# A change to a kernel

A Trainium2 kernel in Tile for eight cores. Each change is traced through the code before it is run; then its result is given, and at the end why.

## The inputs

From the reference program:

~~~python
D_MODEL = 2048
BATCH = 1
SEQ = 1024
DEPTH = 1
CHUNK = 64
D_MIX = D_MODEL
RMS_EPS = 1e-6
RWKV_WIDTH = D_MIX // 2
RWKV_HEAD = 64
RWKV_HEADS = RWKV_WIDTH // RWKV_HEAD
DECAY_RANK = max(32, int(round(1.8 * RWKV_WIDTH ** 0.5 / 32)) * 32)
ICLR_RANK = max(32, int(round(1.8 * RWKV_WIDTH ** 0.5 / 32)) * 32)
GATE_RANK = max(32, int(round(0.6 * RWKV_WIDTH ** 0.8 / 32)) * 32)
RWKV_GN_EPS = 64e-5
RWKV_IN = 3 * RWKV_WIDTH + DECAY_RANK + ICLR_RANK + GATE_RANK
ATTN_WIDTH = D_MIX - RWKV_WIDTH
ATTN_HEAD_DIM = 64
ATTN_HEADS = ATTN_WIDTH // ATTN_HEAD_DIM
ATTN_KV_HEADS = max(1, ATTN_HEADS // 8)
WINDOW = 128
WINDOW_CHUNKS = WINDOW // CHUNK
ATTN_IN = ATTN_WIDTH + 2 * ATTN_KV_HEADS * ATTN_HEAD_DIM
IN_TOTAL = RWKV_IN + ATTN_IN
N_GROUPS = 4
EXPERTS_PER_GROUP = 8
N_EXPERTS = N_GROUPS * EXPERTS_PER_GROUP
TOP_K = 2
EXPERT_HIDDEN = D_MODEL // 4
MOE_BLOCK = 128
kernel_name = 'hybrid_rwkv7_swa_sink_hier_moe'
~~~

The reference program's inputs, by name, type and shape, before any split over the cores:

~~~text
x: bfloat16 [1, 1024, 2048]
norm_mix_g: bfloat16 [1, 2048]
w_in: bfloat16 [1, 2048, 4640]
shift_mu: bfloat16 [1, 3360]
w0: bfloat16 [1, 1024]
w_lora_up: bfloat16 [1, 64, 1024]
a0: bfloat16 [1, 1024]
a_lora_up: bfloat16 [1, 64, 1024]
g_lora_up: bfloat16 [1, 160, 1024]
k_k: bfloat16 [1, 1024]
k_a: bfloat16 [1, 1024]
r_k: bfloat16 [1, 16, 64]
ln_x_g: bfloat16 [1, 1024]
ln_x_b: bfloat16 [1, 1024]
attn_sinks: bfloat16 [1, 16]
w_out: bfloat16 [1, 2048, 2048]
norm_ffn_g: bfloat16 [1, 2048]
router_group_w: bfloat16 [1, 2048, 4]
router_group_b: bfloat16 [1, 4]
router_expert_w: bfloat16 [1, 4, 2048, 8]
router_expert_b: bfloat16 [1, 4, 8]
expert_w_gate: bfloat16 [1, 32, 2048, 512]
expert_w_up: bfloat16 [1, 32, 2048, 512]
expert_w_down: bfloat16 [1, 32, 512, 2048]
norm_final_g: bfloat16 [2048]
~~~

## The kernel

This version passes the check below. Parts that the changes do not touch are left out, as marked.

~~~python
import numpy as np
import concourse.bass as bass
from concourse import mybir
DT = mybir.dt
F32, F32R, BF, F16 = DT.float32, DT.float32r, DT.bfloat16, DT.float16
ALU = mybir.AluOpType
ACT = mybir.ActivationFunctionType
AX = mybir.AxisListType
ALL8 = [list(range(8))]
KB = 1024
EC = 0.6065306597126334
CAP = 112
def input_shard_spec():
    ax = ("core_a", "core_b", "hbm")
    return {
        "expert_w_gate": (None, ax, None, None),
        "expert_w_up": (None, ax, None, None),
        "expert_w_down": (None, ax, None, None),
    }
def _consts():
    c = {}
    i = np.arange(128)
    same = (i[:, None] // 64) == (i[None, :] // 64)
# ... lines 24 to 32 left out
    c["IOTA"] = np.tile(i.astype(np.float32)[None, :], (128, 1))
# ... lines 34 to 43 left out
def _attn_bias():
    b = np.zeros((8, 128, 2, 128), np.float32)
    qi = np.arange(64)[:, None]
    kj = np.arange(128)[None, :]
    dist = np.abs(qi + 64 - kj).astype(np.float32)
    for p in range(8):
        for h in range(2):
            s = np.float32(2.0 ** (-8.0 * (2 * p + h + 1) / 16))
            b[p, h * 64:(h + 1) * 64, 0] = -s * dist
            b[p, h * 64:(h + 1) * 64, 1] = -s * dist
            b[p, h * 64:(h + 1) * 64, 1, :64] = -1e30
    return b
def kernel(tc, ins, outs):
    _build(tc, ins, outs[0])
def _build(tc, ins, out, dbg=None):
# ... lines 59 to 65 left out
    with tc.sbuf_pool(name="arena", bufs=1) as ar, tc.psum_pool(name="ps", bufs=1) as pp:
        used = {}
        def T(name, off, shape, dt):
            return ar.tile(shape, dt, name=name, offset=int(off))
        def PS(shape, dt=F32):
            return pp.tile(shape, dt, name="bank", tag="bank", bufs=5)
        def PU(shape, dt=F32):
            return pp.tile(shape, dt, name="ubank", tag="ubank", bufs=3)
        def dump(name, ap):
            if dbg and name in dbg:
                nc.gpsimd.dma_start(dbg[name], ap)
        R0, R1, R2 = 0, 48 * KB, 112 * KB
# ... lines 78 to 81 left out
        def C(n):
            o, w = coff[n]
            return cst[:, o:o + w]
        NV = 64
# ... lines 86 to 105 left out
        GS, GK, GR, GV, GQ = range(5)
        SH = [(0, 3072, 8), (32, 3136, 8), (64, 3200, 20), (96, 4384, 16), (112, 4512, 16)]
        def ld_x(i):
            nc.sync.dma_start(xt[i][:], x[i * 128:(i + 1) * 128, :])
        def ld_w(i, base):
            nc.sync.dma_start(wb[i][:], w_in[:, :, bass.ds(pid * 128 + base, 128)])
# ... lines 112 to 126 left out
        VN = {"gmix": 0, "gffn": 16}
        def lv(name, col, src, n=1):
            VN[name] = col
            nc.sync.dma_start(vec_b[:, col:col + n], src)
        def slc(nm, base):
            return ins[nm][0, bass.ds(pid * 128 + base, 128)].rearrange("(p o) -> p o", o=1)
# ... lines 133 to 147 left out
        DER = col
# ... lines 149 to 157 left out
        def V(n, w=1):
            return vec[:, VN[n]:VN[n] + w]
        junk = T("junk", R1 + 32 * KB, [128, 2048], F32)
        ssm = T("ssm", P7 + 32, [128, 1], F32)
        ssg = T("ssg", P7, [128, 8, 1], F32)
# ... lines 163 to 170 left out
        rst = smallt[:, 8:16]
        xT = [T("xT%d" % h, R1 + h * 32 * KB, [128, 16, 512], F32R) for h in range(2)]
        ev = [0]
        def xpose(i):
            for k4 in range(4):
                pt = PS([128, 4, 128])
                for k in range(4):
                    kk_ = k4 * 4 + k
                    nc.tensor.matmul(pt[:, k, :], lhsT=xt[i][:, kk_ * 128:(kk_ + 1) * 128], rhs=identb[:], start=True, stop=True)
                dst = xT[i // 4][:, k4 * 4:k4 * 4 + 4, (i % 4) * 128:(i % 4 + 1) * 128]
                (nc.vector.tensor_copy if ev[0] % 2 else nc.scalar.copy)(dst, pt[:])
                ev[0] += 1
        nc.vector.tensor_copy(vec[:, 0:16], vec_b[:, 0:16])
        gmx = vec[:, 0:16].rearrange("p (k o) -> p k o", o=1).to_broadcast([128, 16, 128])
        def conv(g, eng):
            if eng == "v":
                nc.vector.tensor_tensor(wr[g][:], wb[g][:], gmx, op=ALU.mult)
            else:
                for k in range(16):
                    nc.scalar.activation(wr[g][:, k, :], wb[g][:, k, :], ACT.Copy, scale=vec[:, k:k + 1])
        ZH = 2080
        zb = [R0, R1 + 22016]
        z = [[T("z%d_%d" % (g, h), zb[h] + g * ZH, [128, 513], F32) for g in range(4)] for h in range(2)]
        zq = [T("zq%d" % h, zb[h] + 4 * ZH, [128, 512], F32R) for h in range(2)]
        def stage1(g, h, between=None):
            pz = PS([128, 512])
            for k in range(16):
                nc.tensor.matmul(pz[:], lhsT=wr[g][:, k, :], rhs=xT[h][:, k, :], start=(k == 0), stop=(k == 15))
            if between:
                between()
            dst = zq[h][:] if g == GQ else z[h][g][:, 1:513]
            nc.vector.tensor_tensor(dst, pz[:], rstd_bc[:, h * 512:(h + 1) * 512], op=ALU.mult)
            if g != GQ:
                if h == 0:
                    nc.gpsimd.memset(z[0][g][:, 0:1], 0.0)
                else:
                    nc.gpsimd.tensor_copy(z[1][g][:, 0:1], z[0][g][:, 512:513])
        def c3(ap):
            return ap.rearrange("p (c t) -> p c t", t=64)
        def mix(g, h, o):
            nm = {GS: "mus", GK: "muk", GR: "mur", GV: "muv"}[g]
            nc.scalar.activation(o[:], z[h][g][:, 1:513], ACT.Copy, scale=V(nm + "_c"))
            if g == GV:
                t = tmp(h, 6, "mvt")
                nc.gpsimd.tensor_scalar(t[:], z[h][g][:, 0:512], V(nm), None, op0=ALU.mult)
                nc.gpsimd.tensor_tensor(o[:], o[:], t[:], op=ALU.add)
            else:
                nc.vector.scalar_tensor_tensor(o[:], z[h][g][:, 0:512], V(nm), o[:], op0=ALU.mult, op1=ALU.add)
        agd = []
        for h in range(2):
            agd.append([nc.dram_tensor("%s_d%d" % (n, h), [r, 512], F32) for n, r in (("wd", 64), ("ad", 64), ("gd", 160), ("kv", 256))])
# ... lines 222 to 236 left out
        TB = [R1, R1 + 32 * KB]
        def tmp(h, i, nm, dt=F32, shape=(128, 512)):
            return T("%s%d" % (nm, h), TB[h] + i * 2048, list(shape), dt)
        gt = rstd_bc
        bv = T("bv", R0, [128, 1024], F32)
        pc = T("pc", P7 + 1024, [128, 16], F32)
        LB = [R0 + 12 * KB, R0 + 30 * KB]
        Bb = [T("Bb%d" % h, LB[h], [128, 8, 128], F32R) for h in range(2)]
        Kb = [T("Kb%d" % h, LB[h] + 4 * KB, [128, 8, 128], F32R) for h in range(2)]
        AR = [T("AR%d" % h, LB[h] + 8 * KB, [128, 8, 192], F32R) for h in range(2)]
        Vb = [T("Vb%d" % h, LB[h] + 14 * KB, [128, 8, 128], F32R) for h in range(2)]
        TMP = [None, None]
        def pre_mix(h):
            D = {}
            TMP[h] = D
            for g, i, nm in ((GK, 0, "mk"), (GR, 1, "mr"), (GV, 2, "mv")):
                D[nm] = tmp(h, i, nm)
                mix(g, h, D[nm])
        def pre_kk(h):
            D = TMP[h]
# ... lines 257 to 267 left out
        def pre_ld(h):
            D = TMP[h]
            D["wa"] = wa = tmp(h, 3, "wa", F32R)
            D["gg"] = gg = tmp(h, 4, "gg", F32R, (80, 2, 512))
            nc.sync.dma_start(wa[0:64, :].bitcast(F32), agd[h][0][:, :])
            nc.sync.dma_start(wa[64:128, :].bitcast(F32), agd[h][1][:, :])
            nc.sync.dma_start(gg[:].bitcast(F32), agd[h][2][:, :].rearrange("(h q) f -> q h f", q=80))
        def pre_lora(h):
            D = TMP[h]
            cs = slice(h * 512, (h + 1) * 512)
            wa, gg = D["wa"], D["gg"]
            sgw, sga = tmp(h, 6, "sgw"), tmp(h, 7, "sga")
# ... lines 280 to 290 left out
            PI = tmp(h, 3, "PI")
# ... lines 292 to 296 left out
            nc.vector.tensor_scalar(sga[:], sga[:], 0.5, 0.5, op0=ALU.mult, op1=ALU.add)
            nc.scalar.copy(gt[:, cs], pb[:])
            nc.gpsimd.tensor_copy(pc[:, h * 8:h * 8 + 8], Pf[:, :, 64])
            k2, t1 = tmp(h, 4, "k2"), tmp(h, 5, "t1")
# ... lines 301 to 304 left out
        def pre_zero(h):
            for tl in (Bb[h], Kb[h], AR[h], Vb[h]):
                nc.gpsimd.memset(tl[0:64, :, 64:128].bitcast(F32), 0.0)
                nc.gpsimd.memset(tl[64:128, :, 0:64].bitcast(F32), 0.0)
        def pre_lay(h):
            D = TMP[h]
            Pf = D["Pf"]
            for e in range(2):
                q = slice(e * 64, e * 64 + 64)
                nc.vector.scalar_tensor_tensor(AR[h][q, :, q], c3(D["kq"][q]), -1.0, Pf[q, :, 0:64], op0=ALU.mult, op1=ALU.mult)
                nc.vector.tensor_tensor(Kb[h][q, :, q], c3(D["k2"][q]), c3(D["PI"][q]), op=ALU.mult)
                nc.scalar.copy(Vb[h][q, :, q], c3(D["mv"][q]))
            nc.vector.tensor_tensor(AR[h][:, :, 128:192], c3(D["mr"][:]), Pf[:, :, 1:65], op=ALU.mult)
            for e in range(2):
                q = slice(e * 64, e * 64 + 64)
                nc.vector.tensor_tensor(Bb[h][q, :, q], c3(D["t1"][q]), c3(D["PI"][q]), op=ALU.mult)
        def pre_bonus(h):
            D = TMP[h]
            cs = slice(h * 512, (h + 1) * 512)
            rk = tmp(h, 6, "rk", F32R)
            nc.gpsimd.tensor_tensor(rk[:], D["mr"][:], D["k2"][:], op=ALU.mult)
            pb = PS([128, 512])
            nc.tensor.matmul(pb[:], lhsT=headk[:], rhs=rk[:], start=True, stop=True)
            nc.vector.tensor_tensor(bv[:, cs], pb[:], D["mv"][:], op=ALU.mult)
        rmask = T("rmask", P7 + 1536, [128, 512], F32)
        nc.gpsimd.memset(rmask[:], 1.0)
        nc.gpsimd.memset(c3(rmask[:])[:, :, 0:1], 0.0)
        msk = T("msk", R2 + 54 * KB + 256, [128, 512], F16)
        PR = P7 + 4096
        grw = T("grw", PR, [128, 16, 36], F32)
        rwb = T("rwb", PR + 2304, [128, 16, 36], BF)
        rbb = T("rbb", PR + 3456, [128, 36], BF)
        rb32 = T("rb32", PR + 3552, [128, 36], F32)
        partial = nc.dram_tensor("partial", [1152, 2048], BF)
        zrow = T("zrow", P7, [128, 1, 512], BF)
        def side_load():
            nc.sync.dma_start(rwb[:, :, 0:4], ins["router_group_w"][0].rearrange("(k p) g -> p k g", p=128))
            for g in range(4):
                nc.sync.dma_start(rwb[:, :, 4 + 8 * g:12 + 8 * g], ins["router_expert_w"][0, g].rearrange("(k p) e -> p k e", p=128))
            nc.sync.dma_start(rbb[:, 0:4], ins["router_group_b"][0:1, :].to_broadcast([128, 4]))
            nc.sync.dma_start(rbb[:, 4:36], ins["router_expert_b"][0].rearrange("(o g) e -> o (g e)", o=1).to_broadcast([128, 32]))
            nc.gpsimd.memset(zrow[:], 0.0)
            for i in range(9):
                nc.sync.dma_start(partial[i * 128:(i + 1) * 128, :].rearrange("p (a b) -> p a b", b=512), zrow[:].to_broadcast([128, 4, 512]))
        def side_prep():
            nc.gpsimd.tensor_tensor(grw[:], rwb[:], vec[:, 16:32].rearrange("p (k o) -> p k o", o=1).to_broadcast([128, 16, 36]), op=ALU.mult)
            nc.gpsimd.tensor_copy(rb32[:], rbb[:])
        xpose(0)
# ... lines 353 to 356 left out
        def rstd_rows():
            nc.scalar.activation(rst, ssg[:].rearrange("p r c -> p (r c)"), ACT.Sqrt, bias=epst, scale=1.0 / 2048)
            nc.vector.reciprocal(rst, rst)
            for h in range(2):
                dg = T("dg%d" % h, R1 + (40 + 2 * h) * KB, [128, 4, 128], F32)
                pb = PS([128, 512])
                nc.vector.tensor_tensor(dg[:], C("ident").rearrange("p (o t) -> p o t", o=1).to_broadcast([128, 4, 128]),
                                        rst[:, h * 4:h * 4 + 4].rearrange("p (r o) -> p r o", o=1).to_broadcast([128, 4, 128]), op=ALU.mult)
                nc.tensor.matmul(pb[:], lhsT=C("ONES"), rhs=dg[:].rearrange("p r t -> p (r t)"), start=True, stop=True)
                nc.vector.tensor_copy(rstd_bc[:, h * 512:(h + 1) * 512], pb[:])
# ... lines 367 to 369 left out
        def derive(name, src, s1, s2, op0, op1):
            nonlocal DER
            VN[name] = DER
            DER += 1
            nc.vector.tensor_scalar(V(name), V(src), s1, s2, op0=op0, op1=op1)
# ... lines 375 to 392 left out
        nc.vector.tensor_copy(EIr[:, 64:192], C("ident"))
        ident16 = T("ident16", P7 + 1152, [128, 128], F16)
        nc.vector.tensor_copy(ident16[:], C("ident"))
        nc.vector.tensor_copy(vec[:, 16:32], vec_b[:, 16:32])
# ... lines 397 to 401 left out
        xpose(7)
        stage1(GQ, 0)
        pre_zero(0)
        pre_mix(0)
        pre_ld(0)
        stage1(GS, 1)
        shared(1)
        pre_kk(0)
        stage1(GK, 1)
        pre_lora(0)
        stage1(GR, 1)
        pre_lay(0)
        stage1(GV, 1)
        pre_bonus(0)
        stage1(GQ, 1)
        def pre1():
            pre_zero(1)
            pre_mix(1)
            pre_ld(1)
            yield
            yield
            pre_kk(1)
            yield
            yield
            pre_lora(1)
            yield
            yield
            pre_lay(1)
            yield
            yield
            pre_bonus(1)
            yield
        w_out = ins["w_out"][0].rearrange("(k p) c -> p k c", p=128)
        wo = [T("wo_r", R1 + 32 * KB, [128, 8, 2048], BF), T("wo_a", R1, [128, 8, 2048], BF)]
        yall = [T("yall%d" % a, R2 + (50 - 2 * a) * KB, [128, 8, 128], F16) for a in range(2)]
        send = [T("send0", R0 + 26 * KB, [128, 8, 128], F16), T("send1", R2 + 52 * KB, [128, 8, 128], F16)]
        def attention():
            qb = T("qb", R1, [128, 16, 128], F32R)
            kp = T("kp", R1 + 8 * KB, [128, 1088], F32R)
            vp32 = T("vp32", R1 + 8 * KB + 4352, [128, 1024], F32R)
            vp = T("vp", R1 + 12 * KB + 4352, [128, 1088], F16)
            bia = T("bia", R1 + 19 * KB, [128, 2, 128], F32)
            sc = T("sc", R1 + 32 * KB, [128, 16, 128], F32)
            p16 = T("p16", R1 + 40 * KB, [128, 16, 128], F16)
            pT = T("pT", R1 + 44 * KB, [128, 16, 128], F16)
            vw = T("vw", R1 + 48 * KB, [128, 16, 128], F16)
            st = T("st", R1 + 52 * KB, [128, 4, 16], F32)
            kvh = pid // 4
            for hh in range(2):
                q = slice(hh * 64, hh * 64 + 64)
                for t in range(2):
                    src = agd[t][3][:, :].rearrange("(j q) f -> j q f", q=32)
                    nc.sync.dma_start(kp[q, 64 + 512 * t:576 + 512 * t].bitcast(F32), src[bass.ds(kvh * 4, 4), 0:16, :])
                    nc.sync.dma_start(vp32[q, 512 * t:512 * t + 512].bitcast(F32), src[bass.ds(kvh * 4, 4), 16:32, :])
            nc.sync.dma_start(bia[:], bdram[bass.ds(pid * 128, 128), :].rearrange("p (a j) -> p a j", a=2))
            side_load()
            nc.gpsimd.memset(kp[:, 0:64].bitcast(F32), 0.0)
            nc.gpsimd.memset(vp[:, 0:64], 0.0)
            nc.gpsimd.memset(qb[0:64, :, 64:128].bitcast(F32), 0.0)
            nc.gpsimd.memset(qb[64:128, :, 0:64].bitcast(F32), 0.0)
            for h in range(2):
                for e in range(2):
# ... lines 464 to 467 left out
            for b4 in range(4):
                pb = PS([128, 4, 128])
                for j in range(4):
                    c = b4 * 4 + j
                    nc.tensor.matmul(pb[:, j, :], lhsT=qb[:, c, :], rhs=kp[:, c * 64:c * 64 + 128], start=True, stop=True)
                if b4 == 0:
                    nc.vector.scalar_tensor_tensor(sc[:, 0, :], pb[:, 0, :], 0.125, bia[:, 1, :], op0=ALU.mult, op1=ALU.add)
                    nc.vector.scalar_tensor_tensor(sc[:, 1:4, :], pb[:, 1:4, :], 0.125, bia[:, 0:1, :].to_broadcast([128, 3, 128]), op0=ALU.mult, op1=ALU.add)
                else:
                    nc.vector.scalar_tensor_tensor(sc[:, b4 * 4:b4 * 4 + 4, :], pb[:], 0.125, bia[:, 0:1, :].to_broadcast([128, 4, 128]), op0=ALU.mult, op1=ALU.add)
                yield
            for b in range(2):
                pv = PS([128, 8, 128], F16)
                for j in range(8):
                    c = b * 8 + j
                    nc.tensor.transpose(pv[:, j, :], vp[:, c * 64:c * 64 + 128], ident16[:])
                nc.scalar.copy(vw[:, b * 8:b * 8 + 8, :], pv[:])
                yield
            for i in range(4):
                nc.sync.dma_start(wo[1][:, 2 * i:2 * i + 2, :], w_out[:, 8 + 2 * i:10 + 2 * i, :])
            nc.vector.tensor_reduce(st[:, 0, :], sc[:], axis=AX.X, op=ALU.max)
            nc.vector.tensor_scalar(st[:, 0, :], st[:, 0, :], V("sink"), -1.0, op0=ALU.max, op1=ALU.mult)
            yield
            for c in range(16):
                nc.scalar.activation(sc[:, c, :], sc[:, c, :], ACT.Exp, bias=st[:, 0, c:c + 1], accum_out=st[:, 1, c:c + 1])
                if c % 4 == 3:
                    yield
            nc.scalar.activation(st[:, 2, :], st[:, 0, :], ACT.Exp, bias=V("sink"))
            nc.vector.tensor_tensor(st[:, 1, :], st[:, 1, :], st[:, 2, :], op=ALU.add)
            nc.vector.reciprocal(st[:, 3, :], st[:, 1, :])
            nc.gpsimd.tensor_tensor(p16[:], sc[:], st[:, 3, :].rearrange("p (c o) -> p c o", o=1).to_broadcast([128, 16, 128]), op=ALU.mult)
            for _ in range(4):
                yield
            for b in range(2):
                pb = PS([128, 8, 128], F16)
                for j in range(8):
                    c = b * 8 + j
                    nc.tensor.transpose(pb[:, j, :], p16[:, c, :], ident16[:])
                nc.vector.tensor_copy(pT[:, b * 8:b * 8 + 8, :], pb[:])
                yield
            for b4 in range(4):
                pb = PS([128, 4, 128])
                for j in range(4):
                    c = b4 * 4 + j
                    nc.tensor.matmul(pb[:, j, :], lhsT=vw[:, c, :], rhs=pT[:, c, :], start=True, stop=True)
                for h in range(2):
                    q = slice(h * 64, h * 64 + 64)
                    nc.vector.tensor_copy(send[1][q, b4 * 2:b4 * 2 + 2, :].rearrange("p s (c t) -> p (s c) t", t=64), pb[q, :, q])
                yield
        hp = T("hp", R0 + 18 * KB, [128, 2048], F32)
        EOFF = {0: (R1, R1 + 16 * KB, R1 + 32 * KB), 1: (R0, R0 + 16 * KB, R0 + 32 * KB),
                2: (R1 + 48 * KB, R2, R2 + 16 * KB), 3: (R1, R1 + 16 * KB, R1 + 32 * KB)}
        def load_w(e, which, after=None, sfx=""):
            nm = ("expert_w_gate", "expert_w_up", "expert_w_down")[which]
            shape = [128, 16, 512] if which < 2 else [128, 4, 2048]
            t = T("w%d_%d%s" % (which, e, sfx), EOFF[e][which], shape, BF)
            src = ins[nm][0, e].rearrange("(k p) c -> p k c", p=128)
            n = shape[1] // 4
            if after is not None:
                nc.vector.tensor_copy(t[0:1, 0::n, 0:1], after.to_broadcast([1, 4, 1]))
            for i in range(4):
                nc.sync.dma_start(t[:, i * n:(i + 1) * n, :], src[:, i * n:(i + 1) * n, :])
            return t
        def send_y(a):
            with tc.collective(replica_groups=ALL8, shared_outs=[yall[a][:]], sems=1, stream="y%d" % a) as cc:
                cc.remote_dma_broadcast_einops(yall[a][:], send[a][:], remote_sem=cc.sems[0], rearrange="R p S f -> S p R f")
                cc.wait_inc(cc.sems[0], 16, acquire=[yall[a][:]])
        W_ = {}
        def oproj_attn():
            send_y(1)
            side_prep()
            nc.vector.tensor_copy(wo[0][0:1, 0::2, 0:1], yall[1][0:1, 0:1, 0:1].to_broadcast([1, 4, 1]))
            for i in range(4):
                nc.sync.dma_start(wo[0][:, 2 * i:2 * i + 2, :], w_out[:, 2 * i:2 * i + 2, :])
            for _ in range(3):
                yield
            for n in range(4):
                cs = slice(n * 512, (n + 1) * 512)
                ph = PS([128, 512])
                for j in range(8):
                    nc.tensor.matmul(ph[:], lhsT=yall[1][:, j, :], rhs=wo[1][:, j, cs], start=(j == 0), stop=(j == 7))
                nc.vector.tensor_tensor(hp[:, cs], ph[:], x_own[:, cs], op=ALU.add)
                yield
            W_[0, 0] = load_w(0, 0)
            W_[0, 1] = load_w(0, 1)
            yield
        NB = 4
        CK = 11008
        def CT(pr, off, shape, dt, nm):
            return T("%s_%d" % (nm, pr), R2 + (pr % NB) * CK + off, shape, dt)
        wbk = []
        for i in range(2 * NB):
            w_ = T("wbk%d" % i, R2 + NB * CK + i * 512, [128, 2, 128], F16)
            nc.gpsimd.memset(w_[:], 0.0)
            wbk.append(w_)
        Yr = T("Yr", R0 + 4 * KB, [128, 1024], F32R)
        s16 = [T("s16_%d" % i, R0 + 10368 + i * 256, [128, 128], F16) for i in range(2)]
        sr = [T("sr_%d" % i, R0 + 10368 + 512 + i * 512, [128, 128], F32R) for i in range(2)]
        nc.gpsimd.memset(s16[0][:], 0.0)
        nc.gpsimd.memset(sr[0][:].bitcast(F32), 0.0)
        def pair(pr):
# ... lines 569 to 571 left out
            F_, VK, TS, RKT, DG = [], [], [], [], []
            for i in range(2):
# ... lines 574 to 577 left out
                nc.tensor.matmul(pb[:, 320:512], lhsT=Kc[:, c, :], rhs=Ac[:, c, :], start=True, stop=True)
                ts_ = CT(pr, i * 896, [128, 448], F16, "ts%d" % i)
                rkt = CT(pr, 1792 + i * 256, [128, 64], F32R, "rkt%d" % i)
                nc.vector.tensor_tensor(ts_[:], pb[:, 0:448], msk[:, 0:448], op=ALU.mult)
# ... lines 582 to 588 left out
            for i in range(2):
# ... lines 590 to 594 left out
                nc.tensor.matmul(p3[:, 384:512], lhsT=Kc[:, c, :], rhs=DG[i][:], start=True, stop=True)
                f_ = CT(pr, 3328 + i * 512, [128, 256], F16, "f%d" % i)
                vk = CT(pr, 4352 + i * 1024, [128, 256], F32R, "vk%d" % i)
                nc.scalar.copy(f_[:], p3[:, 0:256])
# ... lines 599 to 603 left out
            pu = pub[:, 0:256].rearrange("p (i a t) -> p i a t", i=2, a=2)
            u = CT(pr, 6400, [128, 2, 128], F16, "u0")
            for i in range(2):
                c = cl[i]
# ... lines 608 to 613 left out
            for lv_ in range(6):
# ... lines 615 to 622 left out
                if lv_ == 5:
                    break
                xn = CT(pr, 6912 + (lv_ % 2) * 1024, [128, 2, 256], F16, "x%d" % lv_)
                w_ = 256 if lv_ < 4 else 128
                u = CT(pr, 8960 + (lv_ % 2) * 512, [128, 2, 128], F16, "u%d" % (lv_ + 1))
                if lv_ % 2 == 0:
                    nc.scalar.copy(xn[:, :, 0:w_], px[:, :, 0:w_])
                    nc.vector.tensor_copy(u[:], pu.rearrange("p i a t -> p i (a t)"))
                else:
                    nc.vector.tensor_copy(xn[:, :, 0:w_], px[:, :, 0:w_])
                    nc.scalar.copy(u[:], pu.rearrange("p i a t -> p i (a t)"))
# ... lines 634 to 636 left out
            for i in range(2):
                w_ = wbk[(pr % NB) * 2 + i]
                for h in range(2):
                    q = slice(h * 64, h * 64 + 64)
                    (nc.vector.tensor_copy if h else nc.scalar.copy)(w_[q, :, q], pu[q, i])
            yield
            gTs, qTs = [], []
            for i in range(2):
# ... lines 645 to 648 left out
                nc.tensor.matmul(pq[:, 128:192], lhsT=w_[:, 1, :], rhs=TS[i][:, 128:192], start=True, stop=True)
                gT = CT(pr, 9984 + i * 256, [128, 128], F16, "gT%d" % i)
                qT = CT(pr, 10496 + i * 256, [128, 64], F32R, "qT%d" % i)
                nc.vector.tensor_tensor(gT[:], pq[:, 0:128], DG[i][:].bitcast(F32), op=ALU.add)
# ... lines 653 to 671 left out
        def gnorm(h):
            G0 = R0 + 12 * KB
            cs = slice(h * 512, (h + 1) * 512)
            pb = PS([128, 512])
            nc.tensor.matmul(pb[:], lhsT=headr[:], rhs=Yr[:, cs], start=True, stop=True)
            yc = T("yc%d" % h, G0, [128, 512], F32)
            nc.vector.scalar_tensor_tensor(yc[:], pb[:], -1.0 / 64, Yr[:, cs].bitcast(F32), op0=ALU.mult, op1=ALU.add)
            y2 = T("y2%d" % h, G0 + 2048, [128, 512], F32R)
            nc.scalar.activation(y2[:], yc[:], ACT.Square)
            yield
            pv = PS([128, 512])
            nc.tensor.matmul(pv[:], lhsT=headr[:], rhs=y2[:], start=True, stop=True)
            rs = T("rs%d" % h, G0 + 4096, [128, 512], F32)
            nc.scalar.activation(rs[:], pv[:], ACT.Ln, bias=epsg, scale=1.0 / 64)
            nc.scalar.activation(rs[:], rs[:], ACT.Exp, scale=-0.5)
            nc.vector.tensor_tensor(yc[:], yc[:], rs[:], op=ALU.mult)
            nc.vector.tensor_scalar(yc[:], yc[:], V("ln_g"), V("ln_b"), op0=ALU.mult, op1=ALU.add)
            yield
            nc.vector.tensor_tensor(yc[:], yc[:], bv[:, cs], op=ALU.add)
            nc.vector.tensor_tensor(send[0][:, h * 4:h * 4 + 4, :], yc[:].rearrange("p (s t) -> p s t", t=128), gt[:, cs].rearrange("p (s t) -> p s t", t=128), op=ALU.mult)
            yield
        STAG = 3
        active, nxt, age = [], 0, 0
        fill = [pre1(), attention(), oproj_attn()]
        late = []
        done = 0
        while nxt < 8 or active or fill or late:
            if fill:
                try:
                    next(fill[0])
                except StopIteration:
                    fill.pop(0)
            if late:
                try:
                    next(late[0])
                except StopIteration:
                    late.pop(0)
            if nxt < 8 and len(active) < NB and (not active or age >= STAG):
                active.append(pair(nxt))
                nxt += 1
                age = 0
            age += 1
            for g in list(active):
                try:
                    next(g)
                except StopIteration:
                    active.remove(g)
                    done += 1
                    if done in (4, 8):
                        late.append(gnorm(done // 4 - 1))
        if dbg:
            yo = T("yo", R0 + 32 * KB, [128, 1024], F32)
            ya = T("ya", R0 + 36 * KB, [128, 1024], F32)
            nc.vector.tensor_copy(yo[:], send[0][:].rearrange("p a b -> p (a b)"))
            nc.vector.tensor_copy(ya[:], send[1][:].rearrange("p a b -> p (a b)"))
            dump("yr", yo[:])
            dump("ya", ya[:])
            return
        send_y(0)
        gfb = T("gfb", R2 + 24 * KB, [128, 2048], BF)
        nc.sync.dma_start(gfb[:], ins["norm_ffn_g"][0:1, :].to_broadcast([128, 2048]))
        for i in range(2):
            W_[1, i] = load_w(1, i, yall[0][0:1, 0, 0:1])
        h_ = T("h", R2 + 32 * KB, [128, 2048], F32)
        sm = T("sm", R2 + 28 * KB, [128, 192], F32)
        sqj = T("sqj", R2, [128, 2048], F32)
        ph = [PS([128, 512]) for _ in range(4)]
        for j in range(8):
            for n in range(4):
                nc.tensor.matmul(ph[n][:], lhsT=yall[0][:, j, :], rhs=wo[0][:, j, n * 512:(n + 1) * 512], start=(j == 0), stop=(j == 7))
        for n in range(4):
            cs = slice(n * 512, (n + 1) * 512)
            nc.vector.tensor_tensor(h_[:, cs], ph[n][:], hp[:, cs], op=ALU.add)
        nc.scalar.activation(sqj[:], h_[:], ACT.Square, accum_out=sm[:, 0:1])
        nc.scalar.activation(sm[:, 1:2], sm[:, 0:1], ACT.Sqrt, bias=epst, scale=1.0 / 2048)
        nc.vector.reciprocal(sm[:, 1:2], sm[:, 1:2])
        xn = T("xn", R2 + 16 * KB, [128, 2048], BF)
        nc.vector.scalar_tensor_tensor(xn[:], h_[:], sm[:, 1:2], gfb[:], op0=ALU.mult, op1=ALU.mult)
        xall = nc.dram_tensor("xall", [1024, 2048], BF)
        with tc.collective(replica_groups=ALL8, shared_outs=[xall[:, :]], sems=1, stream="xn") as cc:
            cc.remote_dma_broadcast_einops(xall[:, :], xn[:], remote_sem=cc.sems[0], repeat="R p f -> S (R p) f")
            cc.wait_inc(cc.sems[0], 16, acquire=[xall[:, :]])
        hT = T("hT", R2 + 8 * KB, [128, 16, 128], F32)
        for q4 in range(4):
            pb = PS([128, 512])
            for i in range(4):
                k = q4 * 4 + i
                nc.tensor.transpose(pb[:, i * 128:(i + 1) * 128], h_[:, k * 128:(k + 1) * 128], C("ident"))
            (nc.vector.tensor_copy if q4 % 2 else nc.scalar.copy)(hT[:, q4 * 4:q4 * 4 + 4, :].rearrange("p k t -> p (k t)"), pb[:])
        pl = PS([128, 36])
        for k in range(16):
            nc.tensor.matmul(pl[:], lhsT=hT[:, k, :], rhs=grw[:, k, :], start=(k == 0), stop=(k == 15))
        lg = sm[:, 8:44]
        nc.vector.scalar_tensor_tensor(lg, pl[:], sm[:, 1:2], rb32[:], op0=ALU.mult, op1=ALU.add)
        gl_, el_ = sm[:, 8:12], sm[:, 12:44]
        gm = sm[:, 2:3]
        nc.vector.tensor_reduce(gm, gl_, axis=AX.X, op=ALU.max)
        pen = sm[:, 44:48]
        nc.vector.tensor_scalar(pen, gl_, gm, -1e30, op0=ALU.is_lt, op1=ALU.mult)
        ngm = sm[:, 3:4]
        nc.vector.tensor_scalar(ngm, gm, -1.0, None, op0=ALU.mult)
        eg = sm[:, 48:52]
        nc.scalar.activation(eg, gl_, ACT.Exp, bias=ngm, accum_out=sm[:, 4:5])
        elm = sm[:, 64:96]
        nc.vector.tensor_tensor(elm.rearrange("p (g e) -> p g e", e=8), el_.rearrange("p (g e) -> p g e", e=8), pen.rearrange("p (g o) -> p g o", o=1).to_broadcast([128, 4, 8]), op=ALU.add)
        m8 = sm[:, 56:64]
        nc.vector.max(m8, elm)
# ... lines 779 to 787 left out
        nc.vector.tensor_scalar(mk2, elm, m8[:, 1:2], e2, op0=ALU.is_ge, op1=ALU.mult)
        wv = T("wv", PR + 3712, [128, 8, 4], F32)
        nc.vector.tensor_tensor(wv[:].rearrange("p s e -> p (s e)"), ex, mk2, op=ALU.mult)
        W_[0, 2] = load_w(0, 2, wv[0:1, 0, 0:1])
        wl = T("wl", PR + 3840, [128, 8, 4], F32)
        with tc.collective(replica_groups=ALL8, shared_outs=[wl[:]], sems=1, stream="wl") as cc:
            cc.remote_dma_broadcast_einops(wl[:], wv[:], remote_sem=cc.sems[0], rearrange="R p S e -> S p R e")
            cc.wait_inc(cc.sems[0], 16, acquire=[wl[:]])
        XB = PR + 3968
# ... lines 797 to 811 left out
        nc.vector.tensor_scalar(posm[:], posm[:], -1.0, None, op0=ALU.add)
        info = T("info", XB + 544, [128, 8, 4, 4], F16)
        nc.gpsimd.memset(info[:], 1.0)
        nc.gpsimd.tensor_copy(info[:, :, :, 0], C("TOK").rearrange("p (r o) -> p r o", o=1).to_broadcast([128, 8, 4]))
        nc.gpsimd.tensor_copy(info[:, :, :, 1], wl[:])
        mcnt = T("mcnt", XB + 800, [128, 2], F32)
# ... lines 818 to 824 left out
        CI = P5
        XO = R2 + 40 * KB
        def slots(e, sfx=""):
            sel = T("sel%d%s" % (e, sfx), CI + (e % 2) * 2048, [128, 8, CAP], F16)
            nc.vector.tensor_tensor(sel[:], posm[:, :, e:e + 1].to_broadcast([128, 8, CAP]),
                                    C("IOTA")[:, 0:CAP].rearrange("p (o s) -> p o s", o=1).to_broadcast([128, 8, CAP]), op=ALU.is_equal)
            pi = PS([128, 4])
            for r in range(8):
                nc.tensor.matmul(pi[0:CAP, :], lhsT=sel[:, r, :], rhs=info[:, r, e, :], start=(r == 0), stop=(r == 7))
            tf = T("tf%d%s" % (e, sfx), CI + 4096 + e * 64, [128, 4], F32)
            ti = T("ti%d%s" % (e, sfx), CI + 4096 + e * 64 + 32, [128, 2], DT.uint32)
            nc.vector.tensor_copy(tf[0:CAP, :], pi[0:CAP, :])
            nc.vector.tensor_copy(ti[0:CAP, 0:1], tf[0:CAP, 0:1])
            nc.vector.tensor_scalar(tf[0:CAP, 3:4], tf[0:CAP, 2:3], -1.0, 1.0, op0=ALU.mult, op1=ALU.add)
            nc.vector.scalar_tensor_tensor(tf[0:CAP, 3:4], C("PIDX")[0:CAP, 1:2], tf[0:CAP, 3:4], tf[0:CAP, 0:1], op0=ALU.mult, op1=ALU.add)
            nc.vector.tensor_copy(ti[0:CAP, 1:2], tf[0:CAP, 3:4])
            return tf, ti
        def gather(e, ti, sfx=""):
            xg = T("xg%d%s" % (e, sfx), XO + e * 4096, [128, 2048], BF)
            nc.gpsimd.indirect_dma_start(out=xg[0:CAP, :], out_offset=None, in_=xall[:, :], in_offset=bass.IndirectOffsetOnAxis(ap=ti[0:CAP, 0:1], axis=0), bounds_check=1023, oob_is_err=False)
            return xg
        def expert(e, xg, tf, ti, wg, wu, wd, sfx=""):
            xgT = T("xgT%d%s" % (e, sfx), CI, [128, 16, CAP], BF)
            for b in range(2):
                pb = PS([128, 8, CAP], BF)
                for i in range(8):
                    k = b * 8 + i
                    nc.tensor.transpose(pb[:, i, :], xg[0:CAP, k * 128:(k + 1) * 128], identb[0:CAP, 0:CAP])
                (nc.vector.tensor_copy if b else nc.scalar.copy)(xgT[:, b * 8:b * 8 + 8, :], pb[:])
            pg, pu_ = PS([128, 4, CAP]), PS([128, 4, CAP])
            for (pt, w) in ((pg, wg), (pu_, wu)):
                for hh in range(4):
                    for k in range(16):
                        nc.tensor.matmul(pt[:, hh, :], lhsT=w[:, k, hh * 128:(hh + 1) * 128], rhs=xgT[:, k, :], start=(k == 0), stop=(k == 15))
            sg = T("sg%d%s" % (e, sfx), CI + 4608, [128, 4, CAP], F32)
            hid = T("hid%d%s" % (e, sfx), CI + 4608 + 2048, [128, 4, CAP], BF)
            nc.scalar.activation(sg[:], pg[:], ACT.Tanh, scale=0.5)
            nc.vector.tensor_scalar(sg[:], sg[:], 0.5, 0.5, op0=ALU.mult, op1=ALU.add)
            nc.vector.tensor_tensor(sg[:], sg[:], pg[:], op=ALU.mult)
            nc.vector.tensor_tensor(hid[:], sg[:], pu_[:], op=ALU.mult)
            y = T("y%d%s" % (e, sfx), XO + e * 4096, [128, 2048], BF)
            for n in range(4):
                pd = PS([128, 512])
                for hh in range(4):
                    nc.tensor.matmul(pd[0:CAP, :], lhsT=hid[:, hh, :], rhs=wd[:, hh, n * 512:(n + 1) * 512], start=(hh == 0), stop=(hh == 3))
                cs = slice(n * 512, (n + 1) * 512)
                if n % 2:
                    nc.vector.tensor_scalar(y[0:CAP, cs], pd[0:CAP, :], tf[0:CAP, 1:2], None, op0=ALU.mult)
                else:
                    nc.scalar.activation(y[0:CAP, cs], pd[0:CAP, :], ACT.Copy, scale=tf[0:CAP, 1:2])
            nc.gpsimd.indirect_dma_start(out=partial[:, :], out_offset=bass.IndirectOffsetOnAxis(ap=ti[0:CAP, 1:2], axis=0), in_=y[0:CAP, :], in_offset=None, bounds_check=1151, oob_is_err=True, compute_op=ALU.add)
        sl = [slots(e) for e in range(4)]
        xgs = [gather(e, sl[e][1]) for e in range(4)]
        W_[1, 2] = load_w(1, 2, sl[3][0][0:1, 3:4])
        for i in range(3):
            W_[2, i] = load_w(2, i, sl[3][0][0:1, 3:4])
        for e in range(4):
            expert(e, xgs[e], sl[e][0], sl[e][1], W_[e, 0], W_[e, 1], W_[e, 2])
            if e == 0:
                for i in range(3):
                    W_[3, i] = load_w(3, i)
        with tc.If(nround > 0):
            with tc.For_i(0, nround):
                nc.vector.tensor_scalar(posm[:], posm[:], -float(CAP), None, op0=ALU.add)
                for e in range(4):
                    tf, ti = slots(e, "x")
                    xg = gather(e, ti, "x")
                    ww = [load_w(e, i, None, "x") for i in range(3)]
                    expert(e, xg, tf, ti, ww[0], ww[1], ww[2], "x")
        gob = T("gob", R0 + 32 * KB, [128, 2048], BF)
        sq2 = T("sq2", R0 + 36 * KB, [128, 2048], F32)
        fs_ = T("fs_", R0 + 44 * KB, [128, 8], F32)
        ob = T("ob", R2 + 40 * KB, [128, 2048], BF)
        for n in range(4):
            cs = slice(n * 512, (n + 1) * 512)
            an = T("acc%d" % n, R0 + n * 8 * KB, [128, 8, 512], BF)
            with tc.collective(replica_groups=ALL8, shared_outs=[an[:]], sems=1, stream="cmb%d" % (n % 2)) as cc:
                cc.remote_dma_broadcast_einops(an[:], partial[0:1024, cs], remote_sem=cc.sems[0], rearrange="R (S p) f -> S p R f")
                cc.wait_inc(cc.sems[0], 16, acquire=[an[:]])
            pd = PS([128, 512])
            for r in range(8):
                nc.tensor.matmul(pd[:], lhsT=identb[:], rhs=an[:, r, :], start=(r == 0), stop=(r == 7))
            nc.vector.tensor_tensor(h_[:, cs], h_[:, cs], pd[:], op=ALU.add)
            nc.scalar.activation(sq2[:, cs], h_[:, cs], ACT.Square, accum_out=fs_[:, n:n + 1])
        nc.sync.dma_start(gob[:], ins["norm_final_g"][:].rearrange("(o d) -> o d", o=1).to_broadcast([128, 2048]))
        nc.vector.tensor_reduce(fs_[:, 4:5], fs_[:, 0:4], axis=AX.X, op=ALU.add)
        nc.scalar.activation(fs_[:, 5:6], fs_[:, 4:5], ACT.Sqrt, bias=epst, scale=1.0 / 2048)
        nc.vector.reciprocal(fs_[:, 5:6], fs_[:, 5:6])
        nc.vector.scalar_tensor_tensor(ob[:], h_[:], fs_[:, 5:6], gob[:], op0=ALU.mult, op1=ALU.mult)
        every = T("every", R1, [128, 8, 2048], BF)
        with tc.collective(replica_groups=ALL8, shared_outs=[every[:]], sems=1, stream="fin") as cc:
            cc.remote_dma_broadcast_einops(every[:], ob[:], remote_sem=cc.sems[0], repeat="R p f -> S p R f")
            cc.wait_inc(cc.sems[0], 16, acquire=[every[:]])
        nc.sync.dma_start(out[0].rearrange("(r p) d -> p r d", p=128), every[:])
~~~

## The check

Each version is built for the chip and then run in the instruction-level simulator with its race detector on. The run must end, and the outputs must be finite and agree with the reference within bounds. A version can fail by a data race, a semaphore race, a deadlock, NaN or inf, wrong values, a read of memory that it has not written, or a refusal by the build. The simulator fills memory that was never written with NaN and refuses most reads of bytes that still belong to an earlier tile. Tile gives a tile its slot at its first write; tiles of one tag take their slots in the order in which the code first writes them, while other ready work may be reordered; a deadlock over slots is found when the kernel is built.

## Change 1, to the kernel above

~~~diff
--- before.py
+++ after.py
@@ -414,6 +414,15 @@
         stage1(GV, 1)
         pre_bonus(0)
         stage1(GQ, 1)
+        w_out = ins["w_out"][0].rearrange("(k p) c -> p k c", p=128)
+        wo_t = [[T("wo%d%s" % (i, "ra"[a]), R1 + (32, 0)[a] * KB + i * 20 * KB, [128, (5, 3)[i], 2048], BF) for i in range(2)] for a in range(2)]
+        def wo(a, j):
+            return wo_t[a][0][:, j, :] if j < 5 else wo_t[a][1][:, j - 5, :]
+        def ld_wo(a, lo, hi):
+            for j in range(lo, hi, 2):
+                e = min(j + 2, hi)
+                i = 0 if j < 5 else 1
+                nc.sync.dma_start(wo_t[a][i][:, j - 5 * i:e - 5 * i, :], w_out[:, 8 * a + j:8 * a + e, :])
         def pre1():
             pre_zero(1)
             pre_mix(1)
@@ -430,9 +439,8 @@
             yield
             yield
             pre_bonus(1)
-            yield
-        w_out = ins["w_out"][0].rearrange("(k p) c -> p k c", p=128)
-        wo = [T("wo_r", R1 + 32 * KB, [128, 8, 2048], BF), T("wo_a", R1, [128, 8, 2048], BF)]
+            ld_wo(0, 0, 5)
+            yield
         yall = [T("yall%d" % a, R2 + (50 - 2 * a) * KB, [128, 8, 128], F16) for a in range(2)]
         send = [T("send0", R0 + 26 * KB, [128, 8, 128], F16), T("send1", R2 + 52 * KB, [128, 8, 128], F16)]
         def attention():
@@ -441,11 +449,11 @@
             vp32 = T("vp32", R1 + 8 * KB + 4352, [128, 1024], F32R)
             vp = T("vp", R1 + 12 * KB + 4352, [128, 1088], F16)
             bia = T("bia", R1 + 19 * KB, [128, 2, 128], F32)
-            sc = T("sc", R1 + 32 * KB, [128, 16, 128], F32)
-            p16 = T("p16", R1 + 40 * KB, [128, 16, 128], F16)
-            pT = T("pT", R1 + 44 * KB, [128, 16, 128], F16)
-            vw = T("vw", R1 + 48 * KB, [128, 16, 128], F16)
-            st = T("st", R1 + 52 * KB, [128, 4, 16], F32)
+            sc = T("sc", R1 + 53 * KB, [128, 16, 128], F32)
+            p16 = T("p16", R1 + 20 * KB, [128, 16, 128], F16)
+            pT = T("pT", R1 + 28 * KB, [128, 16, 128], F16)
+            vw = T("vw", R1 + 24 * KB, [128, 16, 128], F16)
+            st = T("st", PR + 3968, [128, 4, 16], F32)
             kvh = pid // 4
             for hh in range(2):
                 q = slice(hh * 64, hh * 64 + 64)
@@ -483,8 +491,7 @@
                     nc.tensor.transpose(pv[:, j, :], vp[:, c * 64:c * 64 + 128], ident16[:])
                 nc.scalar.copy(vw[:, b * 8:b * 8 + 8, :], pv[:])
                 yield
-            for i in range(4):
-                nc.sync.dma_start(wo[1][:, 2 * i:2 * i + 2, :], w_out[:, 8 + 2 * i:10 + 2 * i, :])
+            ld_wo(1, 0, 5)
             nc.vector.tensor_reduce(st[:, 0, :], sc[:], axis=AX.X, op=ALU.max)
             nc.vector.tensor_scalar(st[:, 0, :], st[:, 0, :], V("sink"), -1.0, op0=ALU.max, op1=ALU.mult)
             yield
@@ -534,18 +541,18 @@
                 cc.wait_inc(cc.sems[0], 16, acquire=[yall[a][:]])
         W_ = {}
         def oproj_attn():
+            ld_wo(1, 5, 8)
             send_y(1)
             side_prep()
-            nc.vector.tensor_copy(wo[0][0:1, 0::2, 0:1], yall[1][0:1, 0:1, 0:1].to_broadcast([1, 4, 1]))
-            for i in range(4):
-                nc.sync.dma_start(wo[0][:, 2 * i:2 * i + 2, :], w_out[:, 2 * i:2 * i + 2, :])
+            nc.vector.tensor_copy(wo_t[0][1][0:1, 0::2, 0:1], yall[1][0:1, 0:1, 0:1].to_broadcast([1, 2, 1]))
+            ld_wo(0, 5, 8)
             for _ in range(3):
                 yield
             for n in range(4):
                 cs = slice(n * 512, (n + 1) * 512)
                 ph = PS([128, 512])
                 for j in range(8):
-                    nc.tensor.matmul(ph[:], lhsT=yall[1][:, j, :], rhs=wo[1][:, j, cs], start=(j == 0), stop=(j == 7))
+                    nc.tensor.matmul(ph[:], lhsT=yall[1][:, j, :], rhs=wo(1, j)[:, cs], start=(j == 0), stop=(j == 7))
                 nc.vector.tensor_tensor(hp[:, cs], ph[:], x_own[:, cs], op=ALU.add)
                 yield
             W_[0, 0] = load_w(0, 0)
@@ -692,15 +699,21 @@
             yield
         STAG = 3
         active, nxt, age = [], 0, 0
-        fill = [pre1(), attention(), oproj_attn()]
+        fill = [pre1()]
+        fill2 = [attention(), oproj_attn()]
         late = []
         done = 0
-        while nxt < 8 or active or fill or late:
+        while nxt < 8 or active or fill or fill2 or late:
             if fill:
                 try:
                     next(fill[0])
                 except StopIteration:
                     fill.pop(0)
+            if fill2:
+                try:
+                    next(fill2[0])
+                except StopIteration:
+                    fill2.pop(0)
             if late:
                 try:
                     next(late[0])
@@ -730,15 +743,15 @@
         send_y(0)
         gfb = T("gfb", R2 + 24 * KB, [128, 2048], BF)
         nc.sync.dma_start(gfb[:], ins["norm_ffn_g"][0:1, :].to_broadcast([128, 2048]))
-        for i in range(2):
-            W_[1, i] = load_w(1, i, yall[0][0:1, 0, 0:1])
+        W_[1, 0] = load_w(1, 0, yall[0][0:1, 0, 0:1])
+        W_[1, 2] = load_w(1, 2, yall[0][0:1, 0, 0:1])
         h_ = T("h", R2 + 32 * KB, [128, 2048], F32)
         sm = T("sm", R2 + 28 * KB, [128, 192], F32)
         sqj = T("sqj", R2, [128, 2048], F32)
         ph = [PS([128, 512]) for _ in range(4)]
         for j in range(8):
             for n in range(4):
-                nc.tensor.matmul(ph[n][:], lhsT=yall[0][:, j, :], rhs=wo[0][:, j, n * 512:(n + 1) * 512], start=(j == 0), stop=(j == 7))
+                nc.tensor.matmul(ph[n][:], lhsT=yall[0][:, j, :], rhs=wo(0, j)[:, n * 512:(n + 1) * 512], start=(j == 0), stop=(j == 7))
         for n in range(4):
             cs = slice(n * 512, (n + 1) * 512)
             nc.vector.tensor_tensor(h_[:, cs], ph[n][:], hp[:, cs], op=ALU.add)
@@ -758,6 +771,7 @@
                 k = q4 * 4 + i
                 nc.tensor.transpose(pb[:, i * 128:(i + 1) * 128], h_[:, k * 128:(k + 1) * 128], C("ident"))
             (nc.vector.tensor_copy if q4 % 2 else nc.scalar.copy)(hT[:, q4 * 4:q4 * 4 + 4, :].rearrange("p k t -> p (k t)"), pb[:])
+        W_[1, 1] = load_w(1, 1, hT[0:1, 15, 0:1])
         pl = PS([128, 36])
         for k in range(16):
             nc.tensor.matmul(pl[:], lhsT=hT[:, k, :], rhs=grw[:, k, :], start=(k == 0), stop=(k == 15))
@@ -875,11 +889,13 @@
             nc.gpsimd.indirect_dma_start(out=partial[:, :], out_offset=bass.IndirectOffsetOnAxis(ap=ti[0:CAP, 1:2], axis=0), in_=y[0:CAP, :], in_offset=None, bounds_check=1151, oob_is_err=True, compute_op=ALU.add)
         sl = [slots(e) for e in range(4)]
         xgs = [gather(e, sl[e][1]) for e in range(4)]
-        W_[1, 2] = load_w(1, 2, sl[3][0][0:1, 3:4])
         for i in range(3):
             W_[2, i] = load_w(2, i, sl[3][0][0:1, 3:4])
         for e in range(4):
             expert(e, xgs[e], sl[e][0], sl[e][1], W_[e, 0], W_[e, 1], W_[e, 2])
+            if e == 2:
+                gob = T("gob", R0 + 32 * KB, [128, 2048], BF)
+                nc.sync.dma_start(gob[:], ins["norm_final_g"][:].rearrange("(o d) -> o d", o=1).to_broadcast([128, 2048]))
             if e == 0:
                 for i in range(3):
                     W_[3, i] = load_w(3, i)
@@ -891,7 +907,6 @@
                     xg = gather(e, ti, "x")
                     ww = [load_w(e, i, None, "x") for i in range(3)]
                     expert(e, xg, tf, ti, ww[0], ww[1], ww[2], "x")
-        gob = T("gob", R0 + 32 * KB, [128, 2048], BF)
         sq2 = T("sq2", R0 + 36 * KB, [128, 2048], F32)
         fs_ = T("fs_", R0 + 44 * KB, [128, 8], F32)
         ob = T("ob", R2 + 40 * KB, [128, 2048], BF)
@@ -906,7 +921,6 @@
                 nc.tensor.matmul(pd[:], lhsT=identb[:], rhs=an[:, r, :], start=(r == 0), stop=(r == 7))
             nc.vector.tensor_tensor(h_[:, cs], h_[:, cs], pd[:], op=ALU.add)
             nc.scalar.activation(sq2[:, cs], h_[:, cs], ACT.Square, accum_out=fs_[:, n:n + 1])
-        nc.sync.dma_start(gob[:], ins["norm_final_g"][:].rearrange("(o d) -> o d", o=1).to_broadcast([128, 2048]))
         nc.vector.tensor_reduce(fs_[:, 4:5], fs_[:, 0:4], axis=AX.X, op=ALU.add)
         nc.scalar.activation(fs_[:, 5:6], fs_[:, 4:5], ACT.Sqrt, bias=epst, scale=1.0 / 2048)
         nc.vector.reciprocal(fs_[:, 5:6], fs_[:, 5:6])
~~~

### Trace

1. Hunks, in order.
   - `wo` becomes `wo_t[a][i]`. a=0 is at R1+32K (5 rows, 20 KiB) and R1+52K (3 rows, 12 KiB). a=1 is at R1 (20 KiB) and R1+20K (12 KiB). `ld_wo` loads them.
   - `pre1` ends with `ld_wo(0, 0, 5)`.
   - `sc` moves to R1+53K, `p16` to R1+20K, `pT` to R1+28K, `vw` to R1+24K, `st` to PR+3968.
   - `attention` calls `ld_wo(1, 0, 5)`; `oproj_attn` calls `ld_wo(1, 5, 8)` and `ld_wo(0, 5, 8)`, with a marker copy on `wo_t[0][1]`.
   - `fill2` runs attention beside `pre1`.
   - After `send_y(0)`, W_[1,0] and W_[1,2] are loaded; W_[1,1] moves after `hT`.
   - `gob` and its DMA move from after the overflow loop to `e == 2` of the expert loop.

2. `ld_wo` indices. (0,0,5) gives j=0 e=2, j=2 e=4, j=4 e=5, all with i=0: rows 0:2, 2:4, 4:5. (a,5,8) gives j=5 e=7, rows 0:2 of tile 1, source 8a+5:8a+7; then j=7 e=8, row 2:3, source 8a+7:8a+8. All 8 rows are written. `wo(a, j)` returns row j or j-5, so the matmul operands are [128, 512] slices as before. The marker `[0:1, 0::2, 0:1]` of a 3-row tile names rows 0 and 2, matching `[1, 2, 1]` and both DMA pieces.

3. Attention addresses. `qb` is 0..8K, `kp` 8K..12.25K, `vp32` to 16.25K, `vp` 16.25K to 18.375K, `bia` 19..20K. Tile wo0a covers 0..20K; its load is written after the score matmuls, the adds that read `bia` and both `vp` transposes. `sc` at 53..61K lies inside wo1r (52..64K), loaded only in `oproj_attn`. These close by lifetime.

4. Does attention running early harm `z[1]`? z1_0 starts at R1+22016 and zq1 ends at R1+32384, under p16, vw and pT. On trip 1 `next(fill[0])` runs first, and `pre_mix(1)` reads all of z1 there. The zq reads are in left-out lines of attention's first step. `vw` is first written on attention's sixth step. The new tiles wait for the old readers, and `pre1` waits for nothing of attention on these bytes, so there is no cycle over them.

5. Trip counts. `pre1` has 9 yields and keeps its pace, so pairs 4 to 7 see their inputs as before. Attention has 1+4+2+1+4+4+2+4 = 22 yields and ends on trip 23. `oproj_attn` starts on trip 24 and first writes `hp` on trip 27. `hp` is R0+18K..26K, over Kb[0] and AR[0]; pair 3 starts on trip 10. Where `pair` last reads AR[0] is in left-out lines, so whether pair 3 is past it by trip 27 cannot be counted. Would a later read be a fault? The passing text answers. It wrote `load_w(1, 1, yall[0]...)` at R0+16K..32K before the code line that reads `hp[:, cs]`, over the same bytes. It passes, so a new tile's first write waits until the old tile's readers have been scheduled, and those readers may go ahead of it. An `hp` write would likewise wait for pair 3. Pair 3 needs no result of `oproj_attn` in the printed lines, so no cycle is shown.

6. `st` is 4*16*4 = 256 bytes at PR+3968; `wl` occupies PR+3840..3968, so they abut. XB uses the same start but only after routing. The printed lines show no other live user there.

7. PSUM. Attention's `PS` tiles are each evacuated in the step that writes them. The interleaved steps keep a common code order over the five slots. Part of `pair` is left out; no circular wait appears in what is printed.

8. Weight moves. W_[1,2] is R0+32K..48K, over Bb[1]..Vb[1], whose pairs are finished. W_[1,1] is R0+16K..32K, now after the `hp` reads, a safer place. The marker source `hT[0:1, 15, 0:1]` has the same [1,1] form as `yall[0][0:1, 0, 0:1]`; VectorE casts F32 to BF. `hT` row 15 is written by the copy at q4=3 above it.

9. `gob` move. `gob = T("gob", R0 + 32 * KB, [128, 2048], BF)` covers R0+32K..36K. Its DMA is written at e=2. Expert 1, the last reader of W_[1,2] on those bytes, has been written by then, so the first write can get its place. Who uses the bytes between that write and the read `nc.vector.scalar_tensor_tensor(ob[:], h_[:], fs_[:, 5:6], gob[:], ...)`?
   - W_[3] goes to R1..R1+48K: no overlap.
   - `an` tiles end at R0+32K; `sq2` starts at R0+36K: no overlap.
   - The overflow loop runs `ww = [load_w(e, i, None, "x") for i in range(3)]`. For e=1, i=2 the offset is `EOFF[1][2]` = R0+32K, shape [128, 4, 2048] BF, 16 KiB: R0+32K..48K. This covers all of `gob`.

10. Can Tile resolve that overlap by reordering, as in step 5? The w2_1x first write sits inside `tc.If` / `tc.For_i`; it needs `gob` released. `gob` is released after its last read, the `ob` line. That read needs `h_` and `fs_`, built from the `an` collectives, which read `partial`, which the loop's `expert(e, ..., "x")` accumulates into. So the read cannot move ahead of the loop, and the loop body's load cannot begin while `gob` is held. The `gob` DMA is written before the `If`, on the same bytes, and its place is taken before the block; the contents of the `If` form a discrete unit that nothing outside may interleave with. The chain is: w2_1x waits for `gob`'s release, the release waits for the `ob` read, the `ob` read comes after the loop, and the loop contains w2_1x. It is closed.

11. Does this depend on `nround` being positive? The loop body is scheduled whether or not it runs, since `nround` is a runtime value. The slot conflict is therefore met at build time even for inputs with no overflow. In the text before, `gob` was created after the loop and the cycle did not exist. The other loop tiles still find their places: R1, R0..32K, R1+48K, R2 and R2+16K hold nothing read after the loop (`h_` is R2+32K..40K, `ob` R2+40K later).

12. Weighing. Steps 2 to 4, 6 and 8 close; steps 5 and 7 rest partly on left-out lines but show no cycle. The `gob` move gives a circular wait on the bytes R0+32K..36K, present on every schedule and found when the kernel is built. Were the builder to let the overlap through, a run with no overflow round could still be right; that is the remaining doubt. The forecast is a deadlock over `gob` and w2_1x.

Verdict before the run: it deadlocks (chance of passing: 12 in 100).

### Result

The version deadlocked.

~~~text
concourse.bass_interp.DeadlockException: Deadlock detected!
Tile w2_1x_3584 (needed by I-3316, BassTileConditionalBlock from kernel.py::902) is waiting for a slot of tag 'offset=32768 bytes=16384 bufs=1 align_bytes=32' of pool 'arena' (bufs=1); live tiles on the bytes of that tag's free slots: gob_3129.
If tiles on the same bytes must be live at the same time, give one of them other bytes, for example with offset= or a larger ring window.
Core 0, ins I-4223, InstRemoteDMABroadcastHostgenTriggerAnt from kernel.py::916 deadlocked waiting for instruction I-3575, InstDMACopy from kernel.py::536 to start in instruction I-4223
Core 0, ins I-4225, InstRemoteDMABroadcastHostgenTriggerAnt from kernel.py::917 deadlocked waiting for instruction I-3551, InstDMACopy from kernel.py::889 to complete in instruction I-4225
Core 0, ins I-4225, InstRemoteDMABroadcastHostgenTriggerAnt from kernel.py::917 deadlocked waiting for instruction I-3773, InstDMACopy from kernel.py::889 to complete in instruction I-4225
Core 0, ins I-4225, InstRemoteDMABroadcastHostgenTriggerAnt from kernel.py::917 deadlocked waiting for instruction I-4223, InstRemoteDMABroadcastHostgenTriggerAnt from kernel.py::916 to complete in instruction I-4225
Core 0, ins I-4226, InstRemoteWaitInc from kernel.py::918 deadlocked waiting for instruction I-4225, InstRemoteDMABroadcastHostgenTriggerAnt from kernel.py::917 to complete in instruction I-4226
Core 0, ins I-4226, InstRemoteWaitInc from kernel.py::918 deadlocked waiting for instruction I-4223, InstRemoteDMABroadcastHostgenTriggerAnt from kernel.py::916 to start in instruction I-4226
Core 0, ins I-4228, InstMatmult from kernel.py::921 deadlocked waiting for instruction I-4226, InstRemot
~~~

## Trying a fix

Steps 9 to 12 found it: `w2_1x_3584`, offset 32768 and 16384 bytes, is refused by live `gob_3129`. The repair must create `gob` after the overflow block. No printed 4 KiB range is shown free throughout, so relocation would rest on left-out allocations.

~~~diff
--- before.py
+++ after.py
@@ -894,7 +894,4 @@
         for e in range(4):
             expert(e, xgs[e], sl[e][0], sl[e][1], W_[e, 0], W_[e, 1], W_[e, 2])
-            if e == 2:
-                gob = T("gob", R0 + 32 * KB, [128, 2048], BF)
-                nc.sync.dma_start(gob[:], ins["norm_final_g"][:].rearrange("(o d) -> o d", o=1).to_broadcast([128, 2048]))
             if e == 0:
                 for i in range(3):
@@ -908,4 +905,6 @@
                     ww = [load_w(e, i, None, "x") for i in range(3)]
                     expert(e, xg, tf, ti, ww[0], ww[1], ww[2], "x")
+        gob = T("gob", R0 + 32 * KB, [128, 2048], BF)
+        nc.sync.dma_start(gob[:], ins["norm_final_g"][:].rearrange("(o d) -> o d", o=1).to_broadcast([128, 2048]))
         sq2 = T("sq2", R0 + 36 * KB, [128, 2048], F32)
         fs_ = T("fs_", R0 + 44 * KB, [128, 8], F32)
~~~

`w2_1x` can now take its bytes, and `gob` follows once the block has released them. Its load still stands before the combine collectives; `an` ends at R0+32K and `sq2` starts at R0+36K, so neither overlaps it. The remaining risk is a fault hidden by the deadlock, in the interleaved attention or the moved weight loads, where parts of `pair` and the `tmp` tiles are left out. The printed lines show none, so a pass is likelier. Chance of passing: 80 in 100.

The patched version passed the check.

The run confirms that the cycle is gone and the rest of the change passes; the patched version was not run on a chip. The patch cures the fault and gives up starting `gob`'s load before expert 3 and the overflow block. The try's sentence that the repair "must create `gob` after the overflow block" is too strong: the message also offers "give one of them other bytes"; no printed line shows such a free range.

## Why change 1 failed

A tile keeps its bytes until its last reader, and a conditional block is scheduled as one unit, so a tile live across it cannot share bytes with a tile written inside. The message shows `gob_3129` live on the bytes that w2_1x needs; the second half comes from the way `tc.If` blocks are scheduled. Before the change the creation of `gob` stood after the overflow loop, so the loop's expert weights had been released first.

On a chip. The build stops while the instructions are being ordered, so no program exists and nothing reaches a chip.

The trace in hindsight. The forecast was right. Steps 9 and 10 decided it; step 11 rightly added that the value of `nround` does not matter, since the block is scheduled in any case. One sentence of step 4 is false: `pre_mix(1)` does not read all of `z[1]`. It loops over `GK`, `GR` and `GV` only; the reader of `z[1][GS]` is in left-out lines. The slip does not touch the verdict. Step 5 rested on left-out lines of `pair` for the last read of AR[0], step 4 on left-out lines of attention's first step, and step 7 on left-out PSUM uses. The result settles the doubt in step 12: the builder does not let the overlap through. The patched version differs from the failing one only in where `gob` is created and loaded, and it passes, so the moves of `wo_t`, `sc`, `p16`, `pT`, `vw`, `st` and the weights held in that run; the trace named no second fault.

To carry over. When a tile's first write is moved ahead of a conditional or loop block while its last read stays behind it, compare its bytes with every tile that the block itself allocates, including those placed through a shared offset table such as `EOFF`.
